# A change to a kernel

A Trainium2 kernel in raw Bass. Each change is traced through the code before it is run; then its result is given, and at the end why.

## The inputs

From the reference program:

~~~python
D_MODEL = 1024
BATCH = 1
SEQ = 256
DEPTH = 2
CTX_LEN = 256
GRID_W = 64
HEAD_DIM = 64
SSM_WIDTH = 512
SSM_GROUP = 16
SSM_GROUPS = SSM_WIDTH // SSM_GROUP
SSM_STATE = 64
DT_MIN = 0.001
DT_MAX = 0.1
GQA_HEADS = 8
GQA_KV_HEADS = 2
GQA_WIDTH = GQA_HEADS * HEAD_DIM
GQA_KV_WIDTH = GQA_KV_HEADS * HEAD_DIM
NA_HEADS = 8
NA_WIDTH = NA_HEADS * HEAD_DIM
NA_WIN_H = 8
NA_WIN_W = 16
Q_BLOCK = 128
ROPE_BASE = 10000.0
N_BRANCH = 3
IN_WIDTHS = (SSM_WIDTH, GQA_WIDTH, GQA_KV_WIDTH, GQA_KV_WIDTH, NA_WIDTH, NA_WIDTH, NA_WIDTH, N_BRANCH * D_MODEL)
IN_WIDTH = sum(IN_WIDTHS)
N_EXPERTS = 16
N_EXPERT_GROUPS = 4
EXPERTS_PER_GROUP = N_EXPERTS // N_EXPERT_GROUPS
TOP_K = 2
EXPERT_FF = 512
NORM_EPS = 1e-6
kernel_name = "hybrid_s5_gqa_natten_moe_dit"
~~~

The reference program's inputs, by name, type and shape:

~~~text
x: float32 [1, 256, 1024]
c: float32 [1, 1024]
ctx: float32 [1, 256, 1024]
c_ctx: float32 [1024]
w_mod: float32 [2, 1024, 6144]
b_mod: float32 [2, 6144]
norm1_g: float32 [2, 1024]
norm2_g: float32 [2, 1024]
w_in: float32 [2, 1024, 5888]
ssm_lam_re: float32 [2, 2, 32, 64]
ssm_lam_im: float32 [2, 2, 32, 64]
ssm_log_dt: float32 [2, 2, 32]
ssm_b_re: float32 [2, 2, 32, 64, 16]
ssm_b_im: float32 [2, 2, 32, 64, 16]
ssm_c_re: float32 [2, 2, 32, 16, 64]
ssm_c_im: float32 [2, 2, 32, 16, 64]
ssm_d: float32 [2, 512]
ssm_w_glu: float32 [2, 512, 512]
gqa_q_norm_g: float32 [2, 64]
gqa_k_norm_g: float32 [2, 64]
na_rpb: float32 [2, 8, 15, 31]
w_branch: float32 [2, 3, 512, 1024]
w_out: float32 [2, 1024, 1024]
router_w: float32 [1024, 16]
router_b: float32 [16]
moe_w_gate: float32 [2, 16, 1024, 512]
moe_w_up: float32 [2, 16, 1024, 512]
moe_w_down: float32 [2, 16, 512, 1024]
final_norm_g: float32 [1024]
~~~

## The kernel

This version passes the check below. Parts that the changes do not touch are left out, as marked.

~~~python
import math
from contextlib import ExitStack
import numpy as np
import concourse.bass as bass
from concourse import mybir
F32 = mybir.dt.float32
ALU = mybir.AluOpType
ACT = mybir.ActivationFunctionType
AX = mybir.AxisListType
P = 128
D = 1024
KD = D // P
CTX, LAT = 256, 256
NTOK = CTX + LAT
LAYERS = 2
GRID_W = 64
GRID_H = LAT // GRID_W
HD = 64
HEADS = 8
# ... lines 20 to 24 left out
NGRP, GRP, NST = 32, 16, 64
STEP = P // GRP
# ... lines 27 to 32 left out
NEXP, EGRP = 16, 4
# ... lines 34 to 38 left out
SLOT = 2048
# ... lines 40 to 59 left out
    at = {(2 + 3 * r) % n: r for r in range(n)}
    return list(range(SHELVES)) + [SHELVES + at[k] for k in range(n)]
def columns(*sizes):
    at, out = 0, {}
# ... lines 64 to 68 left out
SSM, N_SSM = columns(("lre", NGRP), ("lim", NGRP), ("ldt", NGRP), ("bre", NGRP * GRP), ("bim", NGRP * GRP),
# ... lines 70 to 78 left out
R_FIRST, R_SECOND, R_PICK, R_NONE = 20, 21, 22, 23
# ... lines 80 to 104 left out
def slot_steps(l):
    fill = projections(l)
    mod = lambda of, n: [((of, "mr", n, half), [("mod", of, n, half)]) for half in range(2)]
    def projected(job):
        _, kind, m = (*job, 0)[:3]
# ... lines 110 to 117 left out
    for job in fill[:IN_LOOP]:
# ... lines 119 to 122 left out
        for job in in_loop(fill, q):
# ... lines 124 to 137 left out
    at = {name: i for i, name in enumerate(dict.fromkeys(n for _, names in steps for n in names))}
    order, done, release = list(at), 0, {}
    for i, (job, names) in enumerate(steps):
# ... lines 141 to 147 left out
def used_before_round(l):
    fill, counts, done, q = projections(l), [], 0, 0
    for job, _ in slot_steps(l):
        while q <= NQ and (job[1:] in [("mr", n, 0) for n in [MOD1 + q]] or job[1] == "gate" or
                           job in in_loop(fill, q) or (job[0] == l + 1 and job[2] in next_mod(l, q))):
            counts.append(done)
            q += 1
# ... lines 155 to 160 stand in the diff
        names += [(l, "ms1"), (l, "ms1_sum")] if l == 0 else [(l, "ms1")]
        if l == 0:
            names += mod_jobs(0, range(MOD1))
# ... lines 164 to 180 left out
        n_pairs = len(attention_pairs(l))
        for u in range(n_pairs + LAG + 1):
            names += [(l, "sc", u, 0), (l, "sc", u, 1)] if u < n_pairs else []
# ... lines 184 to 192 stand in the diff
AT, RELEASE = zip(*(slot_tables(l) for l in range(LAYERS)))
N_STATIC = [len(at) for at in AT]
FIRST = [sum(N_STATIC[k] + NEXP * RING for k in range(l)) for l in range(LAYERS)]
USED = [sum(N_STATIC[:l]) for l in range(LAYERS)]
class Link:
    def __init__(self, eng, sem):
        self.eng, self.sem, self.n = eng, sem, 0
    def __call__(self, ins, more=0):
        self.n += 1
        ins.then_inc(self.sem, 1)
        self.eng.wait_ge(self.sem, self.n + more)
def spread(ap, axis, n):
    v = ap.unsqueeze(axis)
    shape = list(v.shape)
    shape[axis] = n
    return v.broadcast_to(shape)
def backbone(nc, xT, wpack, misc, ssm, dskip, rpb, const, outT):
    ctx = ExitStack()
    with ctx:
        def sb(name, shape):
            return ctx.enter_context(nc.sbuf_tensor(name, shape, F32))
        def sem(name):
            return ctx.enter_context(nc.semaphore(name))
        def sems(name, n):
            return [sem(f"{name}{i}") for i in range(n)]
# ... lines 218 to 227 left out
        kv = sb("kv", [P, 2 * NTOK])
# ... lines 229 to 232 left out
        mods = sb("mods", [P, LAYERS, 6, KD, 2])
        amuls = sb("amuls", [P, LAYERS, 2, KD, 2])
        work = sb("work", [P, D])
        csil, qrt, mrow = work[:, 0:256].rearrange("p (k n) -> p k n", k=KD), work[:, 256:512], work[:, 512:]
        roots = sb("roots", [P, 2 * NTOK])
        rstd, qsq = roots[:, 0:NTOK], roots[:, NTOK:]
        qrs = rstd
        raw = rstd
        qg8 = sb("qg8", [P, 1])
# ... lines 242 to 248 stand in the diff
        by_turn = ctx.enter_context(nc.sbuf_tensor("by_turn", [P, 2, NTOK // P], mybir.dt.int32))
        ARENA = 18944
        arena = sb("arena", [P, ARENA])
        def cut(start, shape, parts=P):
            n = int(np.prod(shape))
            assert start + n <= ARENA, (start, shape)
            v = arena[0:parts, start:start + n]
            if len(shape) > 1:
                names = "abcd"[:len(shape)]
                v = v.rearrange(f"p ({' '.join(names)}) -> p {' '.join(names)}", **dict(zip(names, shape)))
            return v, start + n
# ... lines 260 to 263 left out
        bb_on, _ = cut(a0, [(2 * NGRP + 1) * GRP])
# ... lines 265 to 281 left out
        zs, _ = cut(SSM["bre"].start, [(2 * STEP - 1) * GRP])
        tm, a2 = cut(a2, [2, GQ, P])
        a3 = 0
# ... lines 285 to 287 left out
        bias, a4 = cut(a3, [2, HEADS, GRID_H, GRID_W])
# ... lines 289 to 291 left out
        mg0, _ = cut(a3, [KD, NTOK])
# ... lines 293 to 297 left out
        rt, a7 = cut(0, [24, NTOK // P, NEXP])
# ... lines 299 to 322 left out
        ht, a7 = cut(third + SLOT - NTOK // P * D, [NTOK // P, D])
# ... lines 324 to 330 left out
        rest_of[1] = [h[:, :, 0:CTX], x[:, :, 0:CTX]] + rest_of[1]
        N_EARLY = [0, RING]
        N_READY = [3, RING]
        soon_rows = [ring[:, RING - 2 + t // 2, t % 2 * D:(t % 2 + 1) * D] for t in range(NTOK // P)]
        late_rows = [twin[t][:, D:2 * D] for t in range(NTOK // P)]
        tile_ps = ctx.enter_context(nc.psum_tensor("tile_ps", [P, BANKS, 512], F32))
        turn_ps = ctx.enter_context(nc.psum_tensor("turn_ps", [P, 2, 512], F32))
# ... lines 338 to 344 stand in the diff
                       [in_quarters(roots[:]), h[:, KD // 2:, CTX:]]]
        place_rows, part_rows, place_diag, part_diag = (h[:, k:k + 2, CTX:] for k in range(0, KD, 2))
        sum_bank = [turn_ps[:, 0, :], turn_ps[:, 1, :], out_ps[:, 0, :], out_ps[:, 1, :]]
# ... lines 348 to 351 left out
        const_in = sem("const_in")
        slot_in = sems("slot_in", RING)
        slot_used = sem("slot_used")
# ... lines 355 to 357 left out
        dve_link, act_link, pool_link = sem("dve_link"), sem("act_link"), sem("pool_link")
        csil_zero, csil_done, mod_done = sem("csil_zero"), sem("csil_done"), sem("mod_done")
        sq_done, hx_done, h_done, h_odd = sem("sq_done"), sem("hx_done"), sem("h_done"), sem("h_odd")
        ssm_in = sem("ssm_in")
        u_out, ug_in, y_out, y_in = sem("u_out"), sem("ug_in"), sem("y_out"), sem("y_in")
        wm_done, carried = sem("wm_done"), sem("carried")
        z_full, z_free = sems("z_full", 2), sems("z_free", 2)
        y_full, y_free = sem("y_full"), sem("y_free")
        trig_in, trig_out = sem("trig_in"), sem("trig_out")
        cp_other = sem("cp_other")
        pow_done, cp_done, zd_done, tm_in = sem("pow_done"), sem("cp_done"), sem("zd_done"), sem("tm_in")
        qsq_done, qnorm_done, rope_done = sem("qsq_done"), sem("qnorm_done"), sem("rope_done")
        bias_in = sem("bias_in")
        max_done, inv_done, prob_done = sem("max_done"), sem("inv_done"), sem("prob_done")
# ... lines 372 to 378 stand in the diff
        first_full = sem("first_full")
        ring_in, ring_out, y_other, hid_too = sem("ring_in"), sem("ring_out"), sem("y_other"), sem("hid_too")
        per_block = lambda name: [sem(f"{name}_{l}") for l in range(LAYERS)]
# ... lines 382 to 384 left out
        quarter_done = [sem("quarter0"), sem("quarter1"), sem("quarter2"), gu_full[1]]
        turned_hid, hidT_done = per_block("turned_hid"), per_block("hidT_done")
        down_full, y_taken, rows_out = per_block("down_full"), per_block("y_taken"), per_block("rows_out")
        row_full, place_step, share_step = sem("row_full"), sem("place_step"), sem("share_step")
        share_done, sum_done = sem("share_done"), sem("sum_done")
        diag_done, spread_full, rows_built = sem("diag_done"), sem("spread_full"), sem("rows_built")
        rows_in, soon_in = sems("rows_in", NTOK // P), sems("soon_in", NTOK // P)
        by_turn_done, last_out = sem("by_turn_done"), sem("last_out")
        half_sum, pair_sum, turned_sum, moe_done = (
            sem("half_sum"), sem("pair_sum"), sem("turned_sum"), sem("moe_done"))
        fin_done, stored = sem("fin_done"), sem("stored")
# ... lines 396 to 399 left out
        def c(name):
            return con[:, CON[name]]
        def s_(name):
            return sm[:, SSM[name]]
        def bank(job):
            return tile_ps[:, JOB[job] % BANKS, :]
        def wait_full(eng, job, beyond=0):
            n = JOB[job]
            eng.wait_ge(tile_full[n % BANKS], n // BANKS + 1 + beyond)
        def wait_taken(eng, job, beyond=0):
            n = JOB[job]
            eng.wait_ge(tile_free[n % BANKS], n // BANKS + 1 + beyond)
        def wait_bank(pe, job, beyond=0):
            n = JOB[job]
            if n >= BANKS:
                pe.wait_ge(tile_free[n % BANKS], n // BANKS + beyond)
        def full(job, ins):
            ins.then_inc(tile_full[JOB[job] % BANKS], 1)
        def free(job, ins):
            ins.then_inc(tile_free[JOB[job] % BANKS], 1)
# ... lines 420 to 453 left out
        def _(sp):
            sp.dma_start(con[:], const_dram).then_inc(const_in, 16)
            sp.dma_start(mis[:], misc.rearrange("l p n -> p l n")).then_inc(const_in, 16)
            sp.dma_start(x[:], xT.rearrange("(k p) n -> p k n", p=P)).then_inc(const_in, 16)
            def load(dst, arrived, n):
                src = wpack[n].rearrange("p (k n) -> p k n", k=dst.shape[1]) if len(dst.shape) == 3 else wpack[n] if isinstance(n, int) else wpack[bass.ds(n, 1)].rearrange("a p n -> (a p) n")
                sp.dma_start(dst, src).then_inc(arrived, 16)
# ... lines 461 to 467 left out
            for l in range(LAYERS):
                first, n_static, base = FIRST[l], N_STATIC[l], USED[l]
                if l:
                    sp.wait_ge(down_full[l - 1], before(sp, NEXP - SHELVES))
                for n in range(RING):
                    if l and n == 0:
                        for t in range(NTOK // P):
                            sp.wait_ge(rows_in[t], 16)
                    if l and n == RING - 2:
                        sp.wait_ge(pair_sum, NTOK // P)
                    load(ring[:, n, :], slot_in[n], first + n)
                at = RING
                def next_slots(to):
                    for n in range(at, to):
                        sp.wait_ge(slot_used, base + n - RING + 1)
                        load(ring[:, n % RING, :], slot_in[n % RING], first + n)
                    return to
                for q, used in enumerate(used_before_round(l)):
# ... lines 486 to 488 left out
                    sp.wait_ge(zd_done, 2 * (l * NQ + q + 1))
                    if q >= 2:
                        sp.wait_ge(y_full, l * NQ + q - 1)
                    for g in range(GQ - ON_SP, GQ):
                        sp.dma_start(tm[:, q % 2, g], lag_rows(g)).then_inc(tm_in, 16)
                sp.wait_ge(y_free, (l + 1) * NQ)
                for r in range(GRID_H):
                    load_bias(l, r)
                sp.wait_ge(y_out, 16 * (l + 1))
# ... lines 498 to 501 left out
                for o in range(2):
                    sp.wait_ge(out_free[o], (l + 1) * KW)
                sp.wait_ge(glu_done, (l + 1) * KW)
# ... lines 505 to 508 left out
                for n in range(RING):
                    held = (n_static - 1 - n) // RING * RING + n
                    sp.wait_ge(slot_used, base + held + 1)
                    load(ring[:, n, :], slot_in[n], first + n_static + n)
                wait_full(sp, (l, "wo", KD - 1))
                for n in range(N_EARLY[l], N_READY[l]):
                    load(rest_of[l][n], rest_in[n], first + n_static + 2 * RING + n)
                if N_READY[l] < RING:
                    sp.wait_ge(spread_out, 16 * n_spread[l])
                    sp.wait_ge(first_full, RINGED)
                    for n in range(N_READY[l], RING):
                        load(rest_of[l][n], rest_in[n], first + n_static + 2 * RING + n)
                sp.wait_ge(route_done, l + 1)
# ... lines 522 to 527 stand in the diff
                            i = e * RING + n
                            if i == FIFO - 1:
                                sp.wait_ge(spread_full, 2)
                            if i >= FIFO:
                                held, part = divmod(i - FIFO, RING)
                                if held != freed:
                                    freed, done = held, before(sp, held + 1)
                                if part < 4:
                                    sp.wait_ge(quarter_done[part], done)
                                elif part == 4:
                                    sp.wait_ge(down_full[l], done)
                            slot, arrived, _ = fifo(i)
# ... lines 540 to 542 left out
                            for half in range(2):
                                src = wpack[bass.ds(weights + (first + n_static + n), 1), :, half * D:(half + 1) * D]
                                sp.dma_start(slot[half], src.rearrange("a p (k n) -> (a p) k n", k=4)).then_inc(arrived, 16)
                    break
                for e in range(SHELVES, NEXP):
                    last = before(sp, e - 1 if e == NEXP - 1 else e - SHELVES + 1)
                    weights = weights_of(sp, e)
                    for n in range(RING):
                        if n == 0:
                            sp.wait_ge(gu_full[l], last * GU_STEPS[l])
                        if n == 4:
                            sp.wait_ge(down_full[l], last)
                        load(shelf_slots(l, e)[n], shelf_in(l, e, n)[0], weights + (first + n_static + n))
            for m in range(KD):
                sp.wait_ge(fin_done, m + 1)
                sp.dma_start(outT[m * P:(m + 1) * P, :], h[:, m, CTX:]).then_inc(stored, 16)
            sp.wait_ge(stored, 16 * KD)
        @block.tensor
        def _(pe):
            def mm(out, lhsT, rhs, start=True, stop=True):
                return nc.tensor.matmul(out, lhsT, rhs, start=start, stop=stop)
# ... lines 564 to 571 left out
            def product(job, terms, out=None, begin=True, end=True):
                if begin:
                    wait_bank(pe, job)
                out = bank(job) if out is None else out
                for k, (lhsT, rhs) in enumerate(terms):
                    ins = mm(out, lhsT, rhs, k == 0, k == len(terms) - 1)
                    if k == 0 and begin:
                        begin_job(job, ins)
                if end:
                    full(job, ins)
            def mean_square(job, total, nn, c0):
                wait_bank(pe, job)
                for k in range(KD):
                    pe.wait_ge(sq_done, sq_before[nn] + k + 1)
# ... lines 586 to 593 left out
            def warm(n):
                for _ in range(n):
                    mm(out_ps[:, 0, :], c("ident"), con[:, D:D + 512])
# ... lines 597 to 633 left out
            def experts_on_chip(l):
# ... lines 635 to 693 left out
                for n, v in enumerate((place_diag, part_diag)):
                    pe.wait_ge(diag_done, n + 1)
                    mm(tile_ps[:, 2 + n, :], c("model_mean"), v).then_inc(spread_full, 1)
# ... lines 697 to 713 left out
                for k in range(KD):
                    pe.wait_ge(sq_done, sq_before[2 * l + 2] + k + 1)
# ... lines 716 to 719 left out
            for l in range(LAYERS):
# ... lines 721 to 728 left out
                for m in range(KW):
                    if m == 0:
                        w = slot(l, ("u", 0))
                        wait_bank(pe, (l, "u", 0))
# ... lines 733 to 739 stand in the diff
                        full((l, "u", 0), ins)
                    else:
                        project((l, "u", m), slot(l, ("u", m // 2)), m % 2, h, 0)
# ... lines 743 to 871 left out
                for kind, *at in mix_order():
# ... lines 873 to 880 left out
                    if hf + m == 0:
                        if b == 0:
                            pe.wait_ge(glu_done, (l + 1) * KW)
                        else:
                            for O in ((l * 2 + b) * KW - 2, (l * 2 + b) * KW - 1):
# ... lines 886 to 892 stand in the diff
                squared, routed = (l, "ms2"), (l, "rt")
                for job in (squared, routed):
                    wait_bank(pe, job)
# ... lines 896 to 902 stand in the diff
                def score(s):
                    for k in range(KD):
                        wait_taken(pe, (l, "wo", k))
                        ins = mm(bank(routed)[32 * (k % 4):32 * (k % 4) + 32, s * CTX:(s + 1) * CTX],
                                 gained[:, s, k], x[:, k, s * CTX:(s + 1) * CTX], k < 4, k >= 4)
# ... lines 908 to 913 left out
                full(routed, ins)
                tiles = range(c0 // P, NTOK // P)
                job = (l, "ms2_token")
                wait_taken(pe, squared)
                for t in tiles:
                    product(job, [(qsq[:, t * P:(t + 1) * P], c("model_mean")[:, 0:1])],
                            bank(job)[:, t:t + 1], t == tiles[0], t == tiles[-1])
                job = (l, "rt_sum")
                wait_taken(pe, routed)
# ... lines 923 to 950 stand in the diff
                blocks = len(tiles) + 1
                pick = rt[:, R_PICK:R_NONE + 1].rearrange("p k t e -> p (k t) e")[:, tiles[0]:tiles[0] + blocks]
                out = bank(job)[:, 0:blocks * NEXP]
                mm(out, c("before"), pick, True, False)
                for n in range(len(tiles)):
                    after = blocks - 1 - n
# ... lines 957 to 963 stand in the diff
                    for to in sum_bank:
                        mm(to, ysb1[:, 0:P], con[:, D:D + 512], True, False)
                for j in [(l, "rank")] + [(l, "ht", t, n) for t in tiles for n in range(2)]:
                    wait_taken(pe, j)
                if l:
                    mm(tile_ps[:, 0, :], c("ident"), con[:, D:D + 512])
# ... lines 970 to 992 left out
                    nc.tensor.transpose(hid_bank[half], hid[:, half], c("ident")[0:2 * BS1, 0:2 * BS1])\
# ... lines 994 to 1037 left out
                def tile_mean_square(n):
                    t = slice(tiles[n] * P, (tiles[n] + 1) * P)
                    for k in range(KD):
                        pe.wait_ge(sq_done, sq_before[2 * l + 2] + n * KD + k + 1)
# ... lines 1042 to 1057 left out
        def _(act):
            A = nc.scalar.activation
            link = Link(act, act_link)
            def copy(job, out, src):
                wait_full(act, job)
                free(job, nc.scalar.copy(out, src))
            def squares(nn, c0, ready):
                for k in range(KD):
                    ready(k)
                    A(h[:, k, c0:], x[:, k, c0:], ACT.Square).then_inc(sq_done, 1)
            def load_root():
                A(spare[:], c("eps"), ACT.Sqrt)
            def root(job, c0):
                wait_full(act, job)
# ... lines 1072 to 1078 stand in the diff
                                bias=mods[:, nn // 2, 3 * which, k, s:s + 1])
                    ins.then_inc(h_done, 1)
            def copy_rows(l, n):
# ... lines 1082 to 1084 left out
                copy((l, "mr", n), mrow[:], bank((l, "mr", n)))
# ... lines 1086 to 1100 left out
            def time_steps(l):
                act.wait_ge(ssm_in, 32 * (l + 1))
                A(t8[:, 0], s_("ldt"), ACT.Exp).then_inc(trig_out, 1)
            def trigonometry(l):
                act.wait_ge(trig_in, 2 * l + 1)
                A(t8[:, 1], t8[:, 1], ACT.Exp).then_inc(trig_out, 1)
                act.wait_ge(trig_in, 2 * l + 2)
                A(t8[:, 4], t8[:, 2], ACT.Sin).then_inc(trig_out, 1)
                A(t8[:, 5], t8[:, 2], ACT.Sin, scale=0.5).then_inc(trig_out, 1)
            def head_squares(l, m, c0):
# ... lines 1111 to 1118 left out
                A(qsq[:, t:], src, ACT.Square).then_inc(qsq_done, 1)
# ... lines 1120 to 1122 left out
            def experts_on_chip(l):
                def copy_rows_in(r):
                    act.wait_ge(row_full, r + 1)
                    nc.scalar.copy(hrow1, tile_ps[:, 1, 0:256]).then_inc(hrow_ready[l], 1)
                def on_diagonal(v, k):
                    for j in range(2):
                        for t in range(2):
                            ins = A(v[:, j, t * P:(t + 1) * P], c("ident"), ACT.Identity,
                                    scale=rt[:, k + j, CTX // P + t, 0:1])
# ... lines 1132 to 1137 left out
                for n, v in enumerate((place_rows, part_rows)):
                    act.wait_ge(spread_full, n + 1)
                    nc.scalar.mul(v, tile_ps[:, 2 + n, :].rearrange("p (j n) -> p j n", j=2), float(D)).then_inc(rows_built, 1)
                with act.Fori(0, before(act, NEXP)) as r:
                    act.wait_ge(gu_full[l], r + 1)
                    A(hid1, tile_ps[2 * BS1:P, 0, 0:256], ACT.Silu).then_inc(sg_done[l], 1)
# ... lines 1144 to 1156 left out
            for l in range(LAYERS):
# ... lines 1158 to 1195 left out
                for q in range(NQ + 1):
                    if q < NQ:
# ... lines 1198 to 1200 left out
                        nc.scalar.copy(zs[:, (STEP - 1) * GRP:], turn_ps[:, 0, 0:P]).then_inc(z_free[0], 1)
# ... lines 1202 to 1223 left out
                for n in range(len(us) + LAG + 2):
                    if n < len(us):
                        N, nk = n_before[l] + n, us[n][3]
                        for half in range(2):
# ... lines 1228 to 1231 left out
                            free((l, "sc", n, half),
                                 A(probs[:, N % (LAG + 1), half, 0:nk], bank((l, "sc", n, half))[:, 0:nk], ACT.Exp,
                                   bias=smx[:, 0, at:at + 1], accum_out=smx[:, 1, at:at + 1]))
# ... lines 1235 to 1240 left out
                    if B >= 0 and us[B][2] == NTOK - P:
# ... lines 1242 to 1245 left out
                        nc.scalar.copy(bo[1 + br][:, i, c0:], out_ps[:, O % 2, c0:]).then_inc(out_free[O % 2], 1)
# ... lines 1247 to 1253 left out
                for n, (kind, *at) in enumerate(order):
# ... lines 1255 to 1257 left out
                            act.wait_ge(glu_done, l * KW + used[0] + 1)
                        else:
                            wait_taken(act, (l, "br", *used))
# ... lines 1261 to 1277 stand in the diff
                for r in (2, 3):
                    act.wait_ge(first_full, r + 1)
                    for q in range(4):
                        ins = nc.scalar.copy(row_ring[:, r - 2, q * 256:(q + 1) * 256],
# ... lines 1282 to 1285 left out
                with act.Fori(0, n_blocks) as r:
                    for half in range(2):
                        act.wait_ge(gu_full[l], r * 2 + (half + 1))
                        A(hid[:, half], gu_bank[half][2 * BS1:P], ACT.Silu).then_inc(sg_done[l], 1)
                    for half in range(2):
                        act.wait_ge(turned_hid[l], r * 2 + (half + 1))
                        nc.scalar.copy(hidT[:, half], hid_bank[half]).then_inc(hidT_done[l], 1)
# ... lines 1293 to 1303 left out
                def tile_squares(n):
                    t = slice(c0 + n * P, c0 + (n + 1) * P)
                    for k in range(KD):
                        act.wait_ge(moe_done, (l * NTOK // P + n) * KD + k + 1)
                        A(h[:, k, t], x[:, k, t], ACT.Square).then_inc(sq_done, 1)
                load_root()
                act.wait_ge(by_turn_done, 1)
                for t in range(NTOK // P):
                    act.wait_ge(soon_in[t], 16)
                    nc.scalar.mul(soon_rows[t], soon_rows[t], rt[:, R_SOON, t, 0:1]).then_inc(half_sum, 1)
# ... lines 1314 to 1328 left out
        def _(dve):
            link = Link(dve, dve_link)
            TT, TS, STT, CP = dve.tensor_tensor, dve.tensor_scalar, dve.scalar_tensor_tensor, dve.tensor_copy
# ... lines 1332 to 1468 left out
            def weights_in_turn():
# ... lines 1470 to 1472 left out
                TS(first_slot[:], smx[:, 0, 0:NEXP], float(RING), None, ALU.mult).then_inc(turns_done, 1)
# ... lines 1474 to 1481 left out
            def normalise(nn, c0, by):
                for k in range(KD):
                    TT(h[:, k, c0:], x[:, k, c0:], by[:, c0:], ALU.mult).then_inc(hx_done, 1)
            def router_gains(l, segs):
                dve.wait_ge(mod_done, 2 * l + 2)
# ... lines 1487 to 1494 left out
                ins.then_inc(gains_done, 1)
            def route(l, c0):
                t0 = c0 // P
                T = NTOK // P - t0
# ... lines 1499 to 1509 left out
                if l == 0:
                    dve.memset(rt[:, 0, 1], 0.0).then_inc(ring_out, 2)
                    dve.memset(rt[:, 0, 3], 0.0).then_inc(y_other, 1)
                    dve.memset(rt[:, 0, 2], 0.0).then_inc(y_taken[l], 1)
                job = (l, "rt_sum")
                summed = bank(job)[:, t0 * NEXP:(NTOK // P) * NEXP].rearrange("p (t e) -> p t e", e=NEXP)
                logits, n_seg = R(8), T * P // CTX
                wait_full(dve, job)
                free(job, TT(logits, summed, spread(token_rstd[:, t0:], 2, NEXP), ALU.mult))
                wait_taken(dve, job)
                by_seg = logits.rearrange("p (s t) e -> p s t e", s=n_seg)
                shift = shifted.rearrange("p (s e) -> p s e", s=2)[:, 2 - n_seg:]
# ... lines 1522 to 1533 stand in the diff
                link(TT(R(6), R(3), wide(col(5), NEXP), ALU.mult))
                link(TT(R(7), R(6), spread(c("rb"), 1, T), ALU.add))
                grouped = lambda k: R(k).rearrange("p t (g e) -> p (t g) e", e=EGRP)
                table = lambda k: flat(k, TG * EGRP * EGRP).rearrange("p (a e f) -> p a e f", e=EGRP, f=EGRP)
                mine, other = spread(grouped(7), 3, EGRP), spread(grouped(7), 2, EGRP)
                earlier = spread(c("earlier").rearrange("p (e f) -> p e f", e=EGRP), 1, TG)
# ... lines 1540 to 1553 left out
                STT(R(R_PICK), R(16), 1.5, R(1), ALU.is_lt, ALU.mult).then_inc(chosen, 1)
# ... lines 1555 to 1566 left out
                n_rows, key, rank = rt[:, 14, 0, :], rt[:, 15, 0, :], rt[:, 17, 0, :]
# ... lines 1568 to 1588 left out
                if l:
                    CP(place1, rt[:, R_ROW:R_ROW + 2, t0:, 0]).then_inc(place_step, 1)
# ... lines 1591 to 1671 left out
            for l in range(LAYERS):
# ... lines 1673 to 1719 left out
                for q in range(NQ + 1):
# ... lines 1721 to 1745 left out
                    if q <= KW:
# ... lines 1747 to 1749 left out
                        STT(v[:, t:], v[:, t:], g, qrs[:, t:], ALU.mult, ALU.mult).then_inc(qnorm_done, 1)
                us = pairs[l]
                for n in range(len(us) + LAG + 1):
# ... lines 1753 to 1765 left out
                    if 1 <= n <= len(us):
# ... lines 1767 to 1769 left out
                        dve.reciprocal(smx[:, 2, at:at + 2], smx[:, 1, at:at + 2]).then_inc(inv_done, 1)
# ... lines 1771 to 1784 left out
                for n, (kind, *at) in enumerate(mix_order()):
# ... lines 1786 to 1798 left out
                    else:
# ... lines 1800 to 1802 left out
                        free(job, TT(v, bank(job)[:, c0:], s, ALU.mult))
# ... lines 1804 to 1806 left out
                        else:
                            dve.wait_ge(mix_done, mixed - KW + 1)
                        TT(out, out, v, ALU.add).then_inc(mix_done, 1)
# ... lines 1810 to 1815 stand in the diff
                    wait_full(dve, job)
                    for s in segs:
                        t = slice(s * CTX, (s + 1) * CTX)
                        ins = STT(x[:, m, t], bank(job)[:, t], mod[:, 2, m, s:s + 1], x[:, m, t], ALU.mult, ALU.add)
                    free(job, ins)
                for m in range(KD):
                    wait_taken(dve, (l, "wo", m))
                job = (l, "ms2")
                wait_full(dve, job)
# ... lines 1825 to 1835 stand in the diff
                    break
                T = (NTOK - c0) // P
                def rows_by_turn():
                    dve.wait_ge(hot_done, 2)
                    first, second = (rt[:, R_ROW + j, :, 0] for j in range(2))
                    parts = [rt[:, R_PART + j, :, 0] for j in range(2)]
                    swapped, kept = rt[:, 14, :, 0], rt[:, 15, :, 0]
                    of_second, of_first = rt[:, 3, :, 0], rt[:, 0, :, 0]
# ... lines 1844 to 1853 left out
                    CP(by_turn[:], rt[:, 12:14, :, 0]).then_inc(by_turn_done, 1)
# ... lines 1855 to 1879 left out
                def add_rows(n):
# ... lines 1881 to 1883 left out
                    for k in range(KD):
                        xt = x[:, k, t * P:(t + 1) * P]
                        STT(xt, (turn_ps, out_ps)[n % 2][:, k // 4, k % 4 * P:(k % 4 + 1) * P],
                            mod[:, 5, k, t * P // CTX:t * P // CTX + 1], xt, ALU.mult, ALU.add).then_inc(moe_done, 1)
# ... lines 1888 to 1896 left out
                dve.wait_ge(moe_done, (l * NTOK // P + T) * KD)
            root_inverse((LAYERS, "ms1"), CTX)
            for k in range(KD):
                STT(h[:, k, CTX:], x[:, k, CTX:], c("fg")[:, k:k + 1], rstd[:, CTX:], ALU.mult, ALU.mult)\
                    .then_inc(fin_done, 1)
        @block.gpsimd
        def _(pool):
            link = Link(pool, pool_link)
            TT = pool.tensor_tensor
# ... lines 1906 to 1912 stand in the diff
            pool.memset(csil[:], 0.0).then_inc(csil_zero, 1)
            link(pool.memset(own[:], 0.0))
            pool.wait_ge(const_in, 48)
            for l in range(LAYERS):
                modulate_odd(2 * l, 0)
# ... lines 1918 to 1946 left out
                if l == 0:
                    for v in (sorted_in, sorted_out):
                        pool.dma_start(v, wpack[0:SORTED * D // (P * SLOT)]
# ... lines 1950 to 1959 stand in the diff
                pool.wait_ge(filled, 32)
                pool.wait_ge(route_done, l + 1)
                for t in tiles:
                    for n in range(2):
                        wait_taken(pool, (l, "ht", t, n))
                    for j in range(2):
                        pool.indirect_dma_start(sorted_in, bass.IndirectOffsetOnAxis(ap=rows[:, j, t:t + 1], axis=0),
                                                ht[:, t - c0 // P, :], None).then_inc(spread_out, 16)
# ... lines 1968 to 2057 left out
def pack_weights(w_mod, w_in, ssm_w_glu, w_branch, w_out, moe_w_gate, moe_w_up, moe_w_down):
# ... lines 2059 to 2070 left out
    for l in range(LAYERS):
# ... lines 2072 to 2077 left out
        mods = {of: by_block(w_mod[of]) for of in {name[1] for name in AT[l] if name[0] == "mod"}}
# ... lines 2079 to 2099 left out
def kernel(x, c, ctx, c_ctx, w_mod, b_mod, norm1_g, norm2_g, w_in,
# ... lines 2101 to 2110 left out
    tiles = lambda v: np.asarray(v).reshape(LAYERS, -1, P).transpose(0, 2, 1)
# ... lines 2112 to 2139 left out
~~~

## The check

Each version is built for the chip and then run in the instruction-level simulator with its race detector on. The run must end, and the outputs must be finite and agree with the reference within bounds. A version can fail by a data race, a semaphore race, a deadlock, NaN or inf, wrong values, a read of memory that it has not written, or a refusal by the build. The simulator fills memory that was never written with NaN and refuses most reads of bytes that still belong to an earlier tile.

## Change 1, to the kernel above

~~~diff
--- before.py
+++ after.py
@@ -155,6 +155,9 @@
         done += RELEASE[l].get(job, 0)
     return counts
 ON_SP = 2
+HT_FIRST = 5
+def ht_pieces(l):
+    return [(t, n) for t in range(0 if l == 0 else CTX // P, NTOK // P) for n in range(2)]
 def tile_jobs():
     names = []
     for l in range(LAYERS):
@@ -184,9 +187,9 @@
         for kind, *at in mix_order():
             names += [(l, "glu", *at)] if kind == "glu" else [(l, "gate", *at), (l, "br", *at)]
         names += [(l, "shifts")] + [(l, "wo", m) for m in range(KD)]
-        names += [(l, "ms2"), (l, "rt"), (l, "ms2_token"), (l, "rt_sum"), (l, "rstd")]
-        names += [(l, "ht", t, n) for t in range(0 if l == 0 else CTX // P, NTOK // P) for n in range(2)]
-        names += [(l, "rank")]
+        names += [(l, "ms2"), (l, "rt"), (l, "ms2_token"), (l, "rt_sum"), (l, "root_rows")]
+        names += [(l, "ht", *at) for at in ht_pieces(l)[:HT_FIRST]] + [(l, "rank")]
+        names += [(l, "ht", *at) for at in ht_pieces(l)[HT_FIRST:]]
     names.append((LAYERS, "ms1"))
     return {n: i for i, n in enumerate(names)}
 JOB = tile_jobs()
@@ -242,7 +245,7 @@
         smx = sb("smx", [P, 3, 64])
         own = sb("own", [P, 5])
         spare = sb("spare", [P, 1])
-        token_rstd = sb("token_rstd", [P, NTOK // P])
+        token_root, token_rstd = sb("token_root", [P, NTOK // P]), sb("token_rstd", [P, NTOK // P])
         tab = ctx.enter_context(nc.sbuf_tensor("tab", [P, NEXP + 1], mybir.dt.int32))
         first_slot = ctx.enter_context(nc.sbuf_tensor("first_slot", [P, NEXP], mybir.dt.int32))
         rows = ctx.enter_context(nc.sbuf_tensor("rows", [P, 2, NTOK // P], mybir.dt.int32))
@@ -338,7 +341,8 @@
         out_ps = ctx.enter_context(nc.psum_tensor("out_ps", [P, 2, 512], F32))
         gained = mrow[:].rearrange("p (s k e) -> p s k e", s=2, k=KD)
         shift_part, shifted = smx[:, 1, 0:2 * NEXP], smx[:, 2, 0:2 * NEXP]
-        diag = qsq[:].rearrange("p (t n) -> p t n", n=P)
+        token_squares, _ = cut(a3 // 3, [KD, NTOK])
+        root_rows, shift_rows = rstd[0:64], kv[0:64]
         in_quarters = lambda v: v.rearrange("p (k n) -> p k n", k=4)
         extra_slots = [[in_quarters(arena[:, spare_rows:spare_rows + D]), in_quarters(kv[:])],
                        [in_quarters(con[:, 0:D]), in_quarters(work[:])],
@@ -372,7 +376,7 @@
         gelu_done, glu_done, mix_done = sem("gelu_done"), sem("glu_done"), sem("mix_done")
         re_done, chosen, route_done = sem("re_done"), sem("chosen"), sem("route_done")
         turns_done = sem("turns_done")
-        gains_done, diag_rstd, logits_done = sem("gains_done"), sem("diag_rstd"), sem("logits_done")
+        gains_done, logits_done = sem("gains_done"), sem("logits_done")
         twin_in, rest_in = sems("twin_in", RING), sems("rest_in", RING)
         extra_in = sems("extra_in", EXTRA)
         spread_out, filled, hot_done = sem("spread_out"), sem("filled"), sem("hot_done")
@@ -522,6 +526,7 @@
                 sp.wait_ge(turns_done, l + 1)
                 if l:
                     freed = None
+                    wait_full(sp, (l, "ht", *ht_pieces(l)[-1]))
                     for e in range(SHELVES, NEXP):
                         weights = weights_of(sp, e)
                         for n in range(RING):
@@ -733,7 +738,7 @@
                         for k in range(KD):
                             pe.wait_ge(h_done, 2 * l * KD + k + 1)
                             if k % 2:
-                                pe.wait_ge(h_odd, 2 * l * (KD // 2) + k // 2 + 1)
+                                pe.wait_ge(h_odd, l * (KD // 2) + k // 2 + 1)
                             ins = mm(bank((l, "u", 0)), w[:, k, 0:P], h[:, k, :], k == 0, k == KD - 1)
                             if k == 0:
                                 begin_job((l, "u", 0), ins)
@@ -886,7 +891,10 @@
                                 pe.wait_ge(out_free[O % 2], O // 2 + 1)
                     project((l, "br", hf, b, m), slot(l, ("br", hf, b), KW), m, bo[b], c0)
                 pe.wait_ge(gains_done, l + 1)
-                product((l, "shifts"), [(c("model_mean"), shift_part)], bank((l, "shifts"))[:, 0:2 * NEXP])
+                product((l, "shifts"), [(c("model_mean"), shift_part)], bank((l, "shifts"))[:, 0:2 * NEXP], end=False)
+                for s in range(c0 // CTX, 2):
+                    ins = mm(bank((l, "shifts"))[32 * s:32 * s + KD, P:2 * P], mods[:, l, 3, :, s], c("ident"))
+                full((l, "shifts"), ins)
                 pe.wait_ge(mix_done, (l + 1) * 4 * KW)
                 for m in range(KD):
                     project((l, "wo", m), slot(l, ("wo", m // 2)), m % 2, mg[l], c0)
@@ -896,7 +904,7 @@
                 def add_squares(ks):
                     for k in ks:
                         pe.wait_ge(sq_done, sq_before[2 * l + 1] + k + 1)
-                        ins = mm(bank(squared)[32 * (k % 4):32 * (k % 4) + 32, c0:], c("thirty"), h[:, k, c0:], k < 4, k >= 4)
+                        ins = mm(bank(squared)[32 * (k % 4):32 * (k % 4) + 32, c0:], c("thirty"), token_squares[:, k, c0:], k < 4, k >= 4)
                         if k == 0:
                             begin_job(squared, ins)
                     return ins
@@ -923,28 +931,36 @@
                 for t in tiles:
                     product(job, [(raw[:, t * P:(t + 1) * P], c("pick"))],
                             bank(job)[:, t * NEXP:(t + 1) * NEXP], t == tiles[0], t == tiles[-1])
-                job = (l, "rstd")
-                pe.wait_ge(diag_rstd, l + 1)
-                product(job, [(c("model_mean"), qsq[:, c0:])], bank(job)[:, c0:])
-                if l == 0:
-                    with pe.Fori(0, 7):
-                        warm(1)
-                else:
-                    warm(2)
-                for t in tiles:
-                    for n in range(2):
-                        job = (l, "ht", t, n)
-                        wait_bank(pe, job)
-                        for k in range(4):
-                            if t == tiles[0]:
-                                pe.wait_ge(h_done, (2 * l + 1) * KD + 4 * n + k + 1)
-                                if c0 == 0 and k % 2:
-                                    pe.wait_ge(h_odd, (2 * l + 1) * (KD // 2) + (4 * n + k) // 2 + 1)
-                            ins = nc.tensor.transpose(bank(job)[:, k * P:(k + 1) * P],
-                                                      h[:, 4 * n + k, t * P:(t + 1) * P], c("ident"))
-                        full(job, ins)
+                def begin_turn(t, n):
+                    job = (l, "ht", t, n)
+                    wait_bank(pe, job)
+                    for k in range(4):
+                        if t == tiles[0]:
+                            pe.wait_ge(h_done, (2 * l + 1) * KD + 4 * n + k + 1)
+                        mm(bank(job)[:, k * P:(k + 1) * P], h[:, 4 * n + k, t * P:(t + 1) * P], c("ident"), k == 0, False)
+                def add_shift(t, n):
+                    job, rows = (l, "ht", t, n), slice(32 * (t // 2), 32 * (t // 2) + KD)
+                    wait_taken(pe, (l, "root_rows"))
+                    full(job, mm(bank(job), root_rows[rows, t * P:(t + 1) * P], shift_rows[rows, n * 512:(n + 1) * 512],
+                                 False, True))
+                def spread_roots():
+                    job = (l, "root_rows")
+                    wait_taken(pe, (l, "ms2_token"))
+                    for t in tiles:
+                        product(job, [(token_root[:, t:t + 1].broadcast_to([P, 64]), c("ident"))],
+                                bank(job)[0:64, t * P:(t + 1) * P], t == tiles[0], t == tiles[-1])
+                def turn_all(pieces):
+                    for i in range(len(pieces) + 2):
+                        if i < len(pieces):
+                            begin_turn(*pieces[i])
+                        if i == 0 and pieces[0] == ht_pieces(l)[0]:
+                            spread_roots()
+                        if i >= 2:
+                            add_shift(*pieces[i - 2])
+                wait_taken(pe, (l, "shifts"))
+                turn_all(ht_pieces(l)[:HT_FIRST])
                 if l:
-                    warm(2)
+                    warm(1)
                 pe.wait_ge(chosen, l + 1)
                 job = (l, "rank")
                 wait_bank(pe, job)
@@ -957,7 +973,8 @@
                     ins = mm(out[:, (n + 1) * NEXP:], c("model_mean"), spread(pick[:, n], 1, after), False, n == len(tiles) - 1)
                 full(job, ins)
                 if l == 0:
-                    with pe.Fori(0, 9):
+                    turn_all(ht_pieces(l)[HT_FIRST:])
+                    with pe.Fori(0, 5):
                         warm(1)
                 else:
                     pe.wait_ge(y_taken[l], 1)
@@ -1072,7 +1089,7 @@
                 free(job, A(rstd[:, c0:], bank(job)[:, c0:], ACT.Sqrt, bias=c("eps")))
             def modulate(nn, which, c0):
                 for k in range(KD):
-                    act.wait_ge(hx_done, nn * KD + k + 1)
+                    act.wait_ge(hx_done, nn // 2 * KD + k + 1)
                     for s in range(c0 // CTX, 1 if c0 == 0 and k % 2 else 2):
                         ins = A(h[:, k, s * CTX:(s + 1) * CTX], h[:, k, s * CTX:(s + 1) * CTX], ACT.Identity,
                                 scale=amuls[:, nn // 2, which, k, s:s + 1],
@@ -1261,17 +1278,26 @@
                     job = (l, kind, *at)
                     wait_full(act, job)
                     free(job, A(sig[l][:, n % 2], bank(job)[:, c0:], ACT.Sigmoid))
-                squares(2 * l + 1, c0, lambda k: wait_taken(act, (l, "wo", k)))
+                act.wait_ge(mod_done, 2 * l + 2)
+                for k in range(KD):
+                    wait_taken(act, (l, "wo", k))
+                    A(token_squares[:, k, c0:], x[:, k, c0:], ACT.Square).then_inc(sq_done, 1)
+                    for s in range(c0 // CTX, 2):
+                        ins = A(h[:, k, s * CTX:(s + 1) * CTX], x[:, k, s * CTX:(s + 1) * CTX], ACT.Identity,
+                                scale=amuls[:, l, 1, k, s:s + 1])
+                    ins.then_inc(h_done, 1)
                 copy((l, "rt"), raw[:, c0:], bank((l, "rt"))[:, c0:])
                 job = (l, "ms2_token")
                 wait_full(act, job)
-                free(job, A(token_rstd[:, c0 // P:], bank(job)[:, c0 // P:NTOK // P], ACT.Sqrt, bias=c("eps")))
+                free(job, A(token_root[:, c0 // P:], bank(job)[:, c0 // P:NTOK // P], ACT.Sqrt, bias=c("eps")))
                 act.wait_ge(logits_done, l + 1)
                 A(rt[:, 3, c0 // P:], rt[:, 2, c0 // P:], ACT.Exp).then_inc(re_done, 1)
-                modulate(2 * l + 1, 1, c0)
-                for t in range(c0 // P, NTOK // P):
-                    for n in range(2):
-                        copy((l, "ht", t, n), ht[:, t - c0 // P, n * 512:(n + 1) * 512], bank((l, "ht", t, n)))
+                copy((l, "root_rows"), root_rows[:, c0:], bank((l, "root_rows"))[0:64, c0:])
+                for t, n in ht_pieces(l):
+                    job = (l, "ht", t, n)
+                    wait_full(act, job)
+                    free(job, A(ht[:, t - c0 // P, n * 512:(n + 1) * 512], bank(job), ACT.Identity,
+                                scale=token_rstd[:, t:t + 1]))
                 if l:
                     experts_on_chip(l)
                     break
@@ -1522,12 +1548,7 @@
                 link(TT(by_seg, by_seg, spread(shift, 2, CTX // P), ALU.add))
                 link(dve.tensor_reduce(col(1), logits, AX.X, ALU.max))
                 TT(R(2), logits, wide(col(1), NEXP), ALU.subtract).then_inc(logits_done, 1)
-                job = (l, "rstd")
-                wait_full(dve, job)
-                normalise(2 * l + 1, c0, bank(job))
-                dve.wait_ge(hx_done, (2 * l + 2) * KD)
-                free(job, dve.memset(rt[:, R_NONE, 0], 0.0))
-                wait_taken(dve, job)
+                link(dve.memset(rt[:, R_NONE, 0], 0.0))
                 dve.wait_ge(re_done, l + 1)
                 link(dve.tensor_reduce(col(4), R(3), AX.X, ALU.add))
                 link(dve.reciprocal(col(5), col(4)))
@@ -1810,6 +1831,10 @@
                         mixed += 1
                 job = (l, "shifts")
                 wait_full(dve, job)
+                for s in range(c0 // CTX, 2):
+                    at = slice(32 * s, 32 * s + KD)
+                    TT(shift_rows[at].rearrange("p (k n) -> p k n", k=KD), spread(bank(job)[at, P:2 * P], 1, KD),
+                       spread(c("ident")[at, at], 2, P), ALU.mult)
                 free(job, TS(shifted, bank(job)[:, 0:2 * NEXP], float(D), None, ALU.mult))
                 for m in range(KD):
                     job = (l, "wo", m)
@@ -1825,11 +1850,7 @@
                 free(job, CP(qsq[:, c0:], bank(job)[:, c0:]))
                 wait_taken(dve, (l, "ms2_token"))
                 t0 = c0 // P
-                inverse = token_rstd[:, t0:]
-                link(dve.reciprocal(inverse, inverse))
-                T = NTOK // P - t0
-                STT(diag[:, t0:], spread(c("ident"), 1, T), float(D), spread(inverse, 2, P), ALU.mult, ALU.mult)\
-                    .then_inc(diag_rstd, 1)
+                link(dve.reciprocal(token_rstd[:, t0:], token_root[:, t0:]))
                 route(l, c0)
                 if l:
                     experts_on_chip(l)
@@ -1906,7 +1927,7 @@
             def modulate_odd(nn, which):
                 pool.wait_ge(mod_done, nn + 1)
                 for k in range(1, KD, 2):
-                    pool.wait_ge(hx_done, nn * KD + k + 1)
+                    pool.wait_ge(hx_done, nn // 2 * KD + k + 1)
                     v = h[:, k, CTX:]
                     pool.tensor_scalar(v, v, amuls[:, nn // 2, which, k, 1:2], mods[:, nn // 2, 3 * which, k, 1:2],
                                        ALU.mult, ALU.add).then_inc(h_odd, 1)
@@ -1950,10 +1971,8 @@
                                        .rearrange("n p (a d) -> (n p a) d", d=D)).then_inc(filled, 16)
                 c0 = 0 if l == 0 else CTX
                 tiles = range(c0 // P, NTOK // P)
-                if l == 0:
-                    modulate_odd(1, 1)
                 if l:
-                    wait_full(pool, (l, "wo", KD - 1))
+                    wait_full(pool, (l, "ms2"))
                     pool.memset(ysb1, 0.0).then_inc(y_taken[l], 1)
                     pool.memset(share1, 0.0).then_inc(share_done, 1)
                     break
~~~

### Trace

1. Inventory, in the diff's order.
   - `HT_FIRST`, `ht_pieces`: a job list of (t, n).
   - `tile_jobs`: "rstd" becomes "root_rows"; "rank" moves behind the first five "ht" jobs.
   - `token_root` joins `token_rstd` in SBUF. `diag` goes. `token_squares` is cut at `a3 // 3`; `root_rows` lies on `rstd`, `shift_rows` on `kv`.
   - Semaphore `diag_rstd` goes.
   - SP waits for the last "ht" in layer 1.
   - The `h_odd` and `hx_done` targets are rescaled.
   - PE: "shifts" gets extra matmuls, squares are read from `token_squares`, and the turn is rebuilt.
   - ACT: new squares and scaled `h`, a new root, and scaled "ht" copies.
   - DVE: `normalise` for the second norm goes; a shift table is built.
   - Pool: `modulate_odd(1, 1)` goes; the `ysb1` memset waits for "ms2".

2. Algebra. The old result is x·rstd·amul + shift. ACT now writes `h` = x·amul. PE turns it and adds root·shift, and ACT multiplies by `token_rstd`, the reciprocal of `token_root`. This gives rstd·x·amul + shift, the same value.

3. Shift table. `mm(bank(...)[32 * s:32 * s + KD, P:2 * P], mods[:, l, 3, :, s], c("ident"))` has an lhsT of [128, 8] and writes out[k, n] = shift of feature k·128+n. Columns 128..255 lie clear of the first product's 0..31. Each `start=True` clears the bits of its quadrant only and leaves the data, and nothing accumulates there afterwards. DVE multiplies this [8, 8, 128] broadcast by `c("ident")[at, at]`, leaving row k nonzero only in block k. One operand is PSUM and one SBUF, so the one-PSUM-input limit holds. The output is 8·128 = 1024 columns, exactly `kv`'s 2·512.

4. Who else has `kv`? Its attention reads on PE come before "shifts" in queue order, and DVE writes after `wait_full` of "shifts". The PE readers of `shift_rows` wait at `wait_taken(pe, (l, "shifts"))`. That free sits on the `TS` issued after both `TT`s on DVE's FIFO queue. In layer 1 `in_quarters(kv[:])` is also a weight slot. The added `wait_full(sp, (l, "ht", ...[-1]))` comes before those loads and after the last `add_shift`. The same wait covers the turn's reads of `roots` and of the upper half of `h`.

5. Bank rotation. `tile_ps` shares eight banks with `turn_ps` and `out_ps` (two each), so BANKS is at most 4; take 4. Let root_rows be job r.
   - Layer 0: ht0..ht4 are r+1..r+5, rank is r+6, ht5..ht7 are r+7..r+9.
   - i=0: ht0 waits for rt (r-3) to be taken, and root_rows waits for ms2 (r-4).
   - i=1: ht1 waits for ms2_token. i=2: ht2 waits for rt_sum, then ht0 is finished.
   - i=3: ht3 waits for root_rows. i=4: ht4 waits for ht0, whose `add_shift` was issued at i=2.
   - i=5, 6 finish ht3 and ht4. Rank waits for ht1; ht5 waits for ht2.
   - Layer 1: four pieces, rank is r+5 and waits for ht0, and the second slice is empty and never turned.
   No job waits for one issued behind it.

6. Can ACT and DVE block each other? ACT's order is raw copy, token root, `logits_done`, Exp, root_rows copy, then ht. DVE reaches `logits_done` after rt_sum and `token_rstd`. PE issues rt_sum ahead of the turn. DVE's `re_done` needs only ACT's Exp, which precedes the root_rows copy. `chosen` needs no ht. ht5 on needs PE past rank, which needs `chosen`. The chain ends.

7. Written bits. `begin_turn` sets start at k=0 only. That clears the whole 2 KiB bank, and blocks k=1..3 find clear bits and overwrite. `add_shift` with start False then adds over all 512 columns. In between, PE writes only other banks. `spread_roots` uses start per t on disjoint columns, and the data survives the later clears. No add follows there.

8. Operands of `add_shift`: rows 32·(t//2)..+8 on both sides, K=8 at partition 0 or 32, both legal row starts. For t=2,3 the segment is 1, right for latent tokens. Layer 1 has only t=2,3, and its table for s=1 only is written. `root_rows[:, c0:]` covers those tokens.

9. Does `root_rows` overwrite `raw` too early? Both are `rstd`. ACT copies after root_rows is full, which PE signals behind the rt_sum matmuls that read `raw`. PE matmuls complete in order, so the read is over.

10. `token_rstd`. DVE writes it under `link`, and ACT's scale reads follow `logits_done`, later on DVE. `token_root` is read by PE after `wait_taken(pe, (l, "ms2_token"))`, the ACT increment.

11. Counts. `hx_done` now rises only for the first norms: 8 per layer, so `nn // 2 * KD` gives 0 and 8. `h_odd` rises 4 per layer, matching `l * (KD // 2)`. `h_done` still rises 8 per norm, since the `s` loop increments once per k, and `(2 * l + 1) * KD` holds. `sq_done` keeps 8. Pool and ACT agree on `mod_done >= 2l+2` before reading `amuls[:, l, 1]`.

12. ACT writes `h` while gate projections might read it? Every write waits for "wo" k taken, behind all gate matmuls on PE. `x` slice k was finished by DVE at the same free.

13. `R_NONE` memset: formerly on the free of "rstd", now linked, and well before `chosen`. The removed `T` is set again before its later uses on printed lines.

14. `token_squares`: 4096 columns from `a3 // 3`. What lies there? The lines that set `a3` are left out. Three branch outputs `bo` of 4·512 would make a3 = 6144 and the span 2048..6144, below `mg0` and above `rt` (1536). Those readers are done by "wo". SP loads `rest_of[0]` slots 0..2 right after "wo" is full, and their addresses are left out. An overlap there would be a race, but no printed line shows one. In layer 1 `ysb1` evidently lies near it, and its memset now waits for `wait_full(pool, (l, "ms2"))`, after the last reading matmul. PE's use of `ysb1` still waits for `y_taken`.

15. Weighing. Algebra, written bits and counts close, and so does bank order with BANKS taken as 4; buffer reuse closes only in part on printed lines. The riskiest new access is `token_squares` in the arena beside weight loads whose places are unseen; next is `shift_rows` on `kv`, closed by SP's `wait_full` on the last "ht". The forecast is a pass, with a data race as the remaining risk.

Verdict before the run: it passes the check (chance of passing: 82 in 100).

### Result

The version passed the check.

## Why change 1 passed

A near version failed with a data race:

~~~text
RaceCondition: Single-core race (core 0)
WRITE(arena) without proper synchronization with prior op READ(arena) which is PE instruction #6665, but this WRITE is only synchronized with PE instructions through #6664.
Prior Instruction I-8879 :  PE Matmult wait:S[sq_done]>=49 out=[dt.float32@tile_ps_set+1792:[[2048, 32], [1, 256]]] in=[dt.float32@arena_set+2304:[[18944, 128], [1, 256]], dt.float32@con_set+1578:[[1676, 128], [1, 32]]] start_tensor_calc=True stop_tensor_calc=False tile_size=(128, 32) tile_position=(0, 0)  update:S[slot_used]++1
[cut]
~~~

From that version to this one:

~~~diff
--- before.py
+++ after.py
@@ -1973,5 +1973,5 @@
                 tiles = range(c0 // P, NTOK // P)
                 if l:
-                    wait_full(pool, (l, "wo", KD - 1))
+                    wait_full(pool, (l, "ms2"))
                     pool.memset(ysb1, 0.0).then_inc(y_taken[l], 1)
                     pool.memset(share1, 0.0).then_inc(share_done, 1)
~~~

The easiest place to break was the new buffer `token_squares`. The change moves the squares that PE sums from `h` into the arena, at `cut(a3 // 3, [KD, NTOK])`. In layer 1 Pool clears `ysb1` and then `share1`, and with too early a wait it can do so while those squares are still unread. The near version held Pool only with `wait_full(pool, (l, "wo", KD - 1))`, which says nothing about the squares matmuls behind the "wo" job on PE.

Its message fits. The read at arena 2304 with 256 columns is `token_squares[:, 0, c0:]` with `c0` = 256, so the buffer starts at 2048. The output at 1792 is bank 3, column 256. The write is synchronised only through PE #6664, and the read is #6665. The message does not name the writer. Since the one differing line is Pool's wait, it is a Pool write behind that wait: the `ysb1` memset, which comes first, or the `share1` memset after it. The printed lines do not give the place of either.

The passing version waits `wait_full(pool, (l, "ms2"))`. "ms2" is the job those matmuls fill. The line that marks it full is left out, but DVE copies the finished sum behind the same `wait_full`. In the kernel before the change the older wait sufficed, because the squares were then read from `h`, not the arena. The deciding rule comes from the message: a write needs a synchronised order after the last read of its bytes.

On a chip. No chip run of this version is shown, and a pass in the simulator leaves that open.

The trace in hindsight. The forecast was right. Step 14 decided it: it names `token_squares`, `ysb1` and the wait on "ms2". Step 11 is false at "Pool and ACT agree on `mod_done >= 2l+2`": with `modulate_odd(1, 1)` removed, Pool's printed wait is `nn + 1` with `nn` = 2l, thus 2l+1, and it reads `amuls[:, l, 0]`; ACT alone of the two waits for 2l+2. Two guesses prove right: BANKS is 4 (row 2048 / 512), and `a3 // 3` is 2048. Step 14 also rested on left-out lines for the place of `ysb1` and for where "ms2" is marked full. Its doubt about the `rest_of[0]` loads is settled for the simulator by the pass. Step 15 ranked those loads as the risk beside the buffer, where the near run points to Pool's write.

To carry over. When a change moves an operand into a shared arena, find each later writer of those bytes and check that it waits for the last job that reads the operand, not for the job before it.
